# A change to a kernel

A Trainium2 kernel in raw Bass. Each change is traced through the code before it is run; then its result is given, and at the end why.

## The inputs

From the reference program:

~~~python
D_MODEL = 1024
BATCH = 1
SEQ = 512
DEPTH = 1
HEAD_DIM = 64
HEADS_PER_MIXER = 4
N_MIXERS = 4
N_HEADS = N_MIXERS * HEADS_PER_MIXER
MIX_WIDTH = HEADS_PER_MIXER * HEAD_DIM
Q_BLOCK = 128
IDX_HEADS = 8
IDX_DIM = 64
TOPK_KEYS_MAX = 256
DILATED_PAIRS = ((128, 1), (512, 4), (2048, 16))
MOBA_BLOCK = 256
MOBA_TOPK = 3
MOBA_QBLOCK = 64
N_EXPERTS = 16
N_GROUPS = 4
TOPK_GROUPS = 1
TOPK_EXPERTS = 2
D_EXPERT = 512
N_ADA = 6
DN_ALPHA = (2 * DEPTH) ** 0.25
DN_BETA = (8 * DEPTH) ** -0.25
LN_EPS = 1e-5
IN_SPLITS = (N_HEADS * HEAD_DIM, N_HEADS * HEAD_DIM, N_HEADS * HEAD_DIM,
             IDX_HEADS * IDX_DIM, IDX_DIM, IDX_HEADS, HEADS_PER_MIXER)
IN_COLS = sum(IN_SPLITS)
kernel_name = 'hybrid_gated_sparse_mixers_moe'
_drawn_inputs = setup_inputs
def setup_inputs(seed: int = 0) -> dict:
    key = jax.random.key(seed)
    ks = jax.random.split(key, 18)
    def nrm(k, shape, scale):
        return jax.random.normal(k, shape, jnp.float32) * scale
    return {
        'x': nrm(ks[0], (BATCH, SEQ, D_MODEL), 1.0),
        'c': nrm(ks[1], (BATCH, D_MODEL), 1.0),
        'w_in': nrm(ks[2], (DEPTH, D_MODEL, IN_COLS), D_MODEL ** -0.5),
        'b_forget': 2.0 + nrm(ks[3], (DEPTH, HEADS_PER_MIXER), 0.5),
        'w_branch': nrm(ks[4], (DEPTH, N_MIXERS, MIX_WIDTH, D_MODEL), MIX_WIDTH ** -0.5),
        'w_merge_gate': nrm(ks[5], (DEPTH, N_MIXERS, D_MODEL, D_MODEL), D_MODEL ** -0.5),
        'w_out': nrm(ks[6], (DEPTH, D_MODEL, D_MODEL), DN_BETA * D_MODEL ** -0.5),
        'w_ada': nrm(ks[7], (DEPTH, D_MODEL, N_ADA * D_MODEL), 0.5 * D_MODEL ** -0.5),
        'b_ada': nrm(ks[8], (DEPTH, N_ADA * D_MODEL), 0.02),
        'ln1_g': 1.0 + nrm(ks[9], (DEPTH, D_MODEL), 0.02),
        'ln1_b': nrm(ks[10], (DEPTH, D_MODEL), 0.02),
        'ln2_g': 1.0 + nrm(ks[11], (DEPTH, D_MODEL), 0.02),
        'ln2_b': nrm(ks[12], (DEPTH, D_MODEL), 0.02),
        'w_router': nrm(ks[13], (D_MODEL, N_EXPERTS), D_MODEL ** -0.5),
        'b_router': nrm(ks[14], (N_EXPERTS,), 0.01),
        'w_exp_gate': nrm(ks[15], (DEPTH, N_EXPERTS, D_MODEL, D_EXPERT), D_MODEL ** -0.5),
        'w_exp_up': nrm(ks[16], (DEPTH, N_EXPERTS, D_MODEL, D_EXPERT), D_MODEL ** -0.5),
        'w_exp_down': nrm(ks[17], (DEPTH, N_EXPERTS, D_EXPERT, D_MODEL), DN_BETA * D_EXPERT ** -0.5),
    }
def setup_inputs(seed=0):
    import zlib
    import numpy as np
    out = dict(_drawn_inputs(seed))
    spreads = {}
    factors = {}
    for name, (base, spread) in spreads.items():
        noise = np.random.default_rng([zlib.crc32(name.encode()), seed]).standard_normal(out[name].shape)
        drawn = base * np.exp(spread * noise) if base else spread * noise
        out[name] = jnp.asarray(drawn.astype(out[name].dtype))
    for name, factor in factors.items():
        out[name] = (out[name] * factor).astype(out[name].dtype)
    return out
~~~

## The kernel

This version passes the check below. Parts that the changes do not touch are left out, as marked.

~~~python
from contextlib import ExitStack
import numpy as np
import concourse.bass as bass
from concourse import mybir
F32 = mybir.dt.float32
ALU = mybir.AluOpType
ACT = mybir.ActivationFunctionType
AX_X = mybir.AxisListType.X
P = 128
S, D = 512, 1024
ST, KC = S // P, D // P
DH, HPM, MIXERS = 64, 4, 4
MW = DH * HPM
IH = 8
TOPK = min(256, S // 4)
E, DE, GROUPS = 16, 512, 4
FC = DE // P
OFF_Q, OFF_K, OFF_V = 0, D, 2 * D
OFF_QI = 3 * D
OFF_KI = OFF_QI + IH * DH
OFF_WI = OFF_KI + DH
EPS = 1e-5
ALPHA = 2 ** 0.25
SCALE = DH ** -0.5
CAP = P
MASKED = -1e30
TAKEN = -3e38
STEPS = HPM * ST
OFF = [P * i * (i + 1) // 2 for i in range(ST + 1)]
PACK = OFF[ST]
PJ0 = 6
PJN = 24
PJ_END = PJ0 + MIXERS * PJN
# ... lines 34 to 40 left out
    def pack(table):
        return np.concatenate([table[P * i:P * i + P, :P * i + P] for i in range(ST)], axis=1)
# ... lines 43 to 52 left out
def build(nc, a, out):
# ... lines 54 to 60 left out
    rows_dram = nc.dram_tensor("row_bias", [MIXERS, HPM, PACK], F32, kind="Internal").ap()
    x_slots = nc.dram_tensor("x_slots", [E * CAP, D], F32, kind="Internal").ap()
    y_slots = nc.dram_tensor("y_slots", [E * CAP, D], F32, kind="Internal").ap()
    with ExitStack() as ctx:
        def sb(name, shape):
            return ctx.enter_context(nc.sbuf_tensor(name, shape, F32))
        def sem(name):
            return ctx.enter_context(nc.semaphore(name))
        KB = 256
        arena = sb("arena", [P, 96 * KB])
        def part(start_kb, kb):
            return arena[:, start_kb * KB:(start_kb + kb) * KB]
        ring = part(0, 32).rearrange("p (s k n) -> p s k n", s=2, k=KC)
        early = part(32, 32).rearrange("p (s k n) -> p s k n", s=2, k=KC)
# ... lines 75 to 99 left out
        hidT = mask_t[:].rearrange("p a n -> p (a n)")[:, 0:2048].rearrange("p (c n) -> p c n", c=FC)
        silu_t = mask_t[:].rearrange("p a n -> p (a n)")[:, 2048:3072].rearrange("p (c n) -> p c n", c=2)
        room = mask_t[:].rearrange("p a n -> p (a n)")
        hselT = room[:, 0:1024].rearrange("p (k n) -> p k n", k=KC)
        sel_silu = room[:, 1024:1536]
        sel_hid = room[:, 1536:2048].rearrange("p (c n) -> p c n", c=FC)
        soft = sb("soft", [P, 8, 512])
        logit = soft[:, 0:2, :]
        prob = soft[:, 2:4, :]
        probT = soft[:, 4:6, :].rearrange("p s (c n) -> p s c n", c=ST)
        gated = soft[:, 6:8, :]
        x_sel = soft[:, 0:4, :].rearrange("p (s a) n -> p s (a n)", s=2)
        y_sel = soft[:, 4:8, :].rearrange("p (s a) n -> p s (a n)", s=2)
        y_pick = part(0, 32).rearrange("p (t c n) -> p t c n", t=ST, c=2)
        w_ki = soft[:, 6:8, :].rearrange("p a n -> p (a n)").rearrange("p (k n) -> p k n", k=KC)
        eye = sb("eye", [P, P])
        stage = sb("stage", [56, P])
        cols = sb("cols", [P, 56])
        ada_c = sb("ada_c", [P, 6, KC])
        w_if = sb("w_if", [P, KC, 12])
        w_r = sb("w_r", [P, KC, E])
# ... lines 121 to 141 left out
        slot_i = ctx.enter_context(nc.sbuf_tensor("slot_i", [P, 2 * ST], mybir.dt.uint32))
        most = sb("most", [P, 1])
        most_i = ctx.enter_context(nc.sbuf_tensor("most_i", [P, 1], mybir.dt.int32))
        ones = sb("ones", [P, P])
        before = sb("before", [P, P])
        one = {n: sb("o_" + n, [P, ST]) for n in ("a", "b")}
        banks = [ctx.enter_context(nc.psum_tensor(f"bank{i}", [P, 512], F32)) for i in range(8)]
        pj, sc_ps, tr_ps, o_ps = banks[0:2], banks[2:4], banks[4:6], banks[6:8]
# ... lines 150 to 153 left out
        ring_in = [sem("ring_in0"), sem("ring_in1")]
# ... lines 155 to 158 left out
        post_in = sem("post_in")
        xres_in = sem("xres_in")
        cols_t = sem("cols_t")
        cols_r = sem("cols_r")
        early_in = [sem("early_in0"), sem("early_in1")]
        diag_r = sem("diag_r")
        sc2_r = sem("sc2_r")
        rows_full = sem("rows_full")
        grow_r = sem("grow_r")
        ada1_c = sem("ada1_c")
        ada1_r = sem("ada1_r")
        ada2_c = sem("ada2_c")
        ada2_r = sem("ada2_r")
        pj_full = sem("pj_full")
        pj_free = [sem("pj_free0"), sem("pj_free1")]
        xt_full = sem("xt_full")
        h_ready = sem("h_ready")
        fl_full = sem("fl_full")
        fg_step = sem("fg_step")
        fg_ln = sem("fg_ln")
        ix_full = sem("ix_full")
# ... lines 180 to 214 left out
        ones_r = sem("ones_r")
# ... lines 216 to 247 left out
        def _(sp):
            def ring_load(slot, src):
                sp.dma_start(ring[:, slot], src).then_inc(ring_in[slot], 16)
            def ada_half(comp, half):
                return w_ada[:, :, bass.ds(comp * D + 512 * half, 512)]
            def qkv_load(m):
                for j, off in enumerate((OFF_Q, OFF_K, OFF_V)):
                    sp.dma_start(w_qkv[:, j], w_in[:, :, bass.ds(m * MW + off, MW)]).then_inc(qkv_in, 16)
            def gate_load(m, half):
                wg = w_gate_m[bass.ds(m, 1)].rearrange("o (k p) n -> p (o k) n", p=P)
                ring_load(half, wg[:, :, 512 * half:512 * half + 512])
            def row_load(n, j):
                sp.dma_start(row_b[:, j % 2], rows_dram[bass.ds(n, 1), j].partition_broadcast(P)
                             .rearrange("p o n -> p (o n)")).then_inc(row_in[j % 2], 16)
            def branch_load(m):
                sp.dma_start(w_br, w_branch[bass.ds(m, 1)].rearrange("o (k p) n -> p (o k) n", p=P)).then_inc(br_in, 16)
            sp.dma_start(stage[0:8, :], a["c"].rearrange("o (k p) -> (o k) p", p=P)).then_inc(small_in, 16)
            sp.dma_start(stage[8:56, :], a["b_ada"].rearrange("o (k p) -> (o k) p", p=P)).then_inc(small_in, 16)
            sp.dma_start(eye[:], a["eye"]).then_inc(small_in, 16)
            ring_load(0, ada_half(0, 0))
            ring_load(1, ada_half(0, 1))
            for half in range(2):
                sp.dma_start(early[:, half], ada_half(1, half)).then_inc(early_in[half], 16)
            sp.dma_start(tokens[:], x_dram).then_inc(x_in, 16)
            sp.dma_start(w_if[:], w_in[:, :, OFF_WI:OFF_WI + 12]).then_inc(qi_in, 16)
            sp.dma_start(b_f[:], a["b_forget"].rearrange("o h -> h o")).then_inc(qi_in, 16)
            sp.dma_start(w_ki[:, :, 0:DH], w_in[:, :, OFF_KI:OFF_KI + DH]).then_inc(qi_in, 16)
            sp.dma_start(w_ki[:, :, DH:P], w_in[:, :, OFF_KI:OFF_KI + DH]).then_inc(qi_in, 16)
            sp.dma_start(w_qi, w_in[:, :, OFF_QI:OFF_QI + 512]).then_inc(qi_in, 16)
            sp.wait_ge(ada1_c, 4)
            qkv_load(1)
            gate_load(1, 0)
            gate_load(1, 1)
            branch_load(1)
            for i in range(E * CAP // S):
                sp.dma_start(x_slots[S * i:S * i + S], a["x"][0]).then_inc(slots_init, 16)
            sp.dma_start(mask_t[:], a["masks"].rearrange("m p n -> p m n")).then_inc(masks_in, 16)
            sp.dma_start(rows_dram[0:2], a["alibi"][1:3]).then_inc(rows_out, 16)
            sp.dma_start(rows_dram[3], a["alibi"][0]).then_inc(rows_out, 16)
            sp.wait_ge(fg_step, 7)
            for i in range(ST):
                sp.dma_start(rows_dram[2, :, OFF[i]:OFF[i + 1]], fgs[:, 2, 0:P * i + P]).then_inc(rows_out, 16)
            sp.wait_ge(rows_out, 16 * (2 + ST))
            row_load(0, 0)
            row_load(0, 1)
            def rows_late(n):
                sp.wait_ge(bias_r, 4 * n + 1)
                row_load(n, 2)
                sp.wait_ge(bias_r, 4 * n + 2)
                row_load(n, 3)
            def next_loads(n, m):
                rows_late(n)
                sp.wait_ge(pj_full, PJN * n + PJ0 + 8)
                qkv_load(m)
                sp.wait_ge(bias_r, 4 * n + 3)
                row_load(n + 1, 0)
                sp.wait_ge(pj_full, PJN * n + PJ0 + 12)
                ring_load(0, ada_half(n + 2, 0))
                sp.wait_ge(bias_r, 4 * n + 4)
                row_load(n + 1, 1)
                sp.wait_ge(pj_full, PJN * n + PJ0 + 16)
                ring_load(1, ada_half(n + 2, 1))
                for half in range(2):
                    sp.wait_ge(ada2_c, 2 * n + 1 + half)
                    gate_load(m, half)
                sp.wait_ge(pj_full, PJN * n + PJ0 + 24)
                branch_load(m)
            with sp.Fori(0, 2) as n:
                next_loads(n, n + 2)
            next_loads(2, 0)
            rows_late(3)
            for half in range(2):
                sp.wait_ge(pj_full, PJN * 3 + PJ0 + 12 + 4 * half)
                ring_load(half, ada_half(5, half))
            for half in range(2):
                sp.wait_ge(ada2_c, 7 + half)
                ring_load(half, w_out[:, :, 512 * half:512 * half + 512])
            sp.wait_ge(pj_full, PJ_END)
            for row, (name, off) in enumerate((("ln1_g", 0), ("ln1_b", 0), ("ln2_g", 0), ("ln2_b", 0))):
                sp.dma_start(bc[:, 2 + row], a[name][0, off:off + D].partition_broadcast(P)).then_inc(post_in, 16)
            sp.dma_start(w_r[:], a["w_router"].rearrange("(k p) n -> p k n", p=P)).then_inc(post_in, 16)
            sp.dma_start(b_rb[:], a["b_router"].partition_broadcast(P)).then_inc(post_in, 16)
            sp.dma_start(rank[:], a["ranks"][0].partition_broadcast(P)).then_inc(post_in, 16)
            sp.dma_start(before[:], a["before"]).then_inc(post_in, 16)
            sp.wait_ge(pj_free[0], PJ_END // 2)
            sp.wait_ge(pj_free[1], PJ_END // 2)
            sp.dma_start(tokens[:], x_dram).then_inc(xres_in, 16)
            def up_load(slot, e):
                for dst, name in ((w_eg, "w_exp_gate"), (w_eu, "w_exp_up")):
                    src = a[name][0, bass.ds(e, 1)].rearrange("o (k p) n -> p (o k) n", p=P)
                    sp.dma_start(dst[slot], src).then_inc(gu_in[slot], 16)
            def down_load(slot, e):
                src = a["w_exp_down"][0, bass.ds(e, 1)].rearrange("o (k p) n -> p (o k) n", p=P)
                sp.dma_start(w_ed[slot], src).then_inc(dn_in[slot], 16)
# ... lines 342 to 355 left out
                sp.wait_ge(fin_r, t + 1)
                sp.dma_start(out_dram[:, t], tokens[:, t]).then_inc(out_done, 16)
            sp.wait_ge(out_done, 16 * ST)
        @block.tensor
        def _(pe):
            def take(use):
                if use >= 2:
                    pe.wait_ge(pj_free[use % 2], use // 2)
                return pj[use % 2]
            def columns(ps, w, col0):
                for c in range(4):
                    for k in range(KC):
                        mm = pe.matmul(ps[:, col0 + c:col0 + c + 1], w[:, k, c * P:c * P + P],
                                       cols[:, k:k + 1], start=(k == 0), stop=(k == KC - 1))
                return mm
            pe.wait_ge(small_in, 48)
            pe.transpose(tr_ps[0][:, 0:56], stage[:], eye[0:56, 0:56]).then_inc(cols_t, 1)
            pe.wait_ge(cols_r, 1)
            for half in range(2):
                pe.wait_ge(ring_in[half], 16)
                columns(sc_ps[1], ring[:, half], 4 * half).then_inc(ada1_c, 1)
            for half in range(2):
                pe.wait_ge(early_in[half], 16)
                columns(sc_ps[1], early[:, half], 8 + 4 * half).then_inc(ada1_c, 1)
            pe.wait_ge(x_in, 16)
            for k in range(KC):
                if k >= 2:
                    pe.wait_ge(h_ready, k - 1)
                for t in range(ST):
                    mm = pe.transpose(tr_ps[k % 2][:, t * P:t * P + P], tokens[:, t, k * P:k * P + P], eye[:])
                mm.then_inc(xt_full, 1)
            pe.wait_ge(h_ready, KC)
            pe.wait_ge(qi_in, 80)
            for use in range(5):
                lhs = w_qi[:, :, use * P:use * P + P] if use < 4 else w_ki
                ps = take(use)
                for k in range(KC):
# ... lines 393 to 408 left out
            for i in range(1, ST):
                for h in range(IH):
# ... lines 411 to 413 left out
                    pe.matmul(sc_ps[n % 2][:, 0:P * i + P], qiT[lo:lo + DH, h // 2, i * P:i * P + P],
                              kiT[lo:lo + DH, 0:P * i + P], start=True, stop=True).then_inc(ix_full, 1)
                    n += 1
            def mixer(n):
                half = PJ0 // 2 + PJN // 2 * n
                def bank(u):
                    pe.wait_ge(pj_free[u % 2], half + u // 2)
                    return pj[u % 2]
                pe.wait_ge(qkv_in, 48 * n + 48)
                for u in range(4):
                    ps = bank(u)
                    for k in range(KC):
                        mm = pe.matmul(ps[:], w_qkv[:, u // 2, k, (u % 2) * P:(u % 2) * P + P], hT[:, k, :],
                                       start=(k == 0), stop=(k == KC - 1))
                    mm.then_inc(pj_full, 1)
                for t in range(ST):
                    ps = bank(4 + t)
                    for k in range(KC):
                        mm = pe.matmul(ps[:, 0:MW], hT[:, k, t * P:t * P + P], w_qkv[:, 2, k, :],
                                       start=(k == 0), stop=(k == KC - 1))
                    mm.then_inc(pj_full, 1)
                def gate_half(s):
                    c = s // 2
                    if s % 8 == 0:
                        pe.wait_ge(ring_in[s // 8], 32 * n + 32)
                    ps = bank(8 + c) if s % 2 == 0 else pj[c % 2]
                    for k in range(4 * (s % 2), 4 * (s % 2) + 4):
                        mm = pe.matmul(ps[:], ring[:, c // 4, k, (c % 4) * P:(c % 4) * P + P], hT[:, k, :],
                                       start=(k == 0), stop=(k == KC - 1))
                    if s % 2:
                        mm.then_inc(pj_full, 1)
                def scores(s):
                    h, i = divmod(s, ST)
                    lo = DH * (h % 2)
                    if s < 2:
                        pe.wait_ge(ix_relu, IH * (ST - 1))
                    if s >= 2:
                        pe.wait_ge(logits_r, STEPS * n + s - 1)
                    pe.matmul(sc_ps[s % 2][:, 0:P * i + P], qT[lo:lo + DH, h // 2, i * P:i * P + P],
                              kT[lo:lo + DH, h // 2, 0:P * i + P], start=True, stop=True).then_inc(qk_full, 1)
                def turn(s):
                    pe.wait_ge(prob_r, STEPS * n + s + 1)
                    if s >= 2:
                        pe.wait_ge(probT_r, STEPS * n + s - 1)
                    for j in range(s % ST + 1):
                        mm = pe.transpose(tr_ps[s % 2][:, j * P:j * P + P], prob[:, s % 2, j * P:j * P + P], eye[:])
                    mm.then_inc(trans_full, 1)
                def values(s):
                    h, i = divmod(s, ST)
                    lo = DH * (h % 2)
                    pe.wait_ge(probT_r, STEPS * n + s + 1)
                    if s == 0:
                        pe.wait_ge(fg_step, 1)
                    for j in range(i + 1):
                        mm = pe.matmul(o_ps[h // 2][lo:lo + DH, i * P:i * P + P], v_t[:, j, h * DH:h * DH + DH],
                                       probT[:, s % 2, j, :], start=(j == 0), stop=(j == i))
                    mm.then_inc(pv_done, 1)
                pe.wait_ge(pj_free[0], half + 4)
                pe.wait_ge(pj_free[1], half + 4)
                for s in range(STEPS + 2):
                    if s < STEPS:
                        scores(s)
                        gate_half(s)
                    if 1 <= s <= STEPS:
                        turn(s - 1)
                    if s >= 2:
                        values(s - 2)
                for j in range(2):
                    pe.wait_ge(ring_in[j], 32 * n + 48)
                    columns(tr_ps[0], ring[:, j], 4 * j).then_inc(ada2_c, 1)
                pe.wait_ge(br_in, 16 * n + 16)
                pe.wait_ge(o_r, 2 * n + 2)
                for c in range(KC):
                    ps = bank(16 + c)
                    for k in range(2):
                        mm = pe.matmul(ps[:], w_br[:, k, c * P:c * P + P], oT[:, k, :], start=(k == 0), stop=(k == 1))
                    mm.then_inc(pj_full, 1)
                pe.wait_ge(ada2_r, n + 1)
            with pe.Fori(0, 3) as n:
                mixer(n)
            mixer(3)
            for j in range(4):
                pe.wait_ge(diag_r, KC * (j // 2) + KC)
                pe.wait_ge(ones_r, 1)
                if j >= 2:
                    pe.wait_ge(grow_r, j - 1)
                for c in range(4):
                    mm = pe.matmul(o_ps[j % 2][:, c * P:c * P + P], ones[:], diag[:, 4 * (j % 2) + c, :], start=True, stop=True)
                mm.then_inc(rows_full, 1)
            def out_proj(t):
                for half in range(2):
                    if t == 0:
                        pe.wait_ge(ring_in[half], 16 * 10)
                    ps = take(PJ_END + 2 * t + half)
                    for k in range(KC):
                        mm = pe.matmul(ps[:], mixedT[:, k, t * P:t * P + P], ring[:, half, k, :],
                                       start=(k == 0), stop=(k == KC - 1))
                    mm.then_inc(pj_full, 1)
# ... lines 512 to 526 left out
            def count(t):
                pe.wait_ge(count_r, t + 1)
                if t:
                    pe.wait_ge(ahead_r, t)
                for i in range(t, ST + 1 if t == ST - 1 else t + 1):
                    for j in range(min(i + 1, ST)):
                        mm = pe.matmul(sc_ps[1][:, E * i:E * i + E], before[:] if i == j else ones[:], r["m"][:, j, :],
                                       start=(j == 0), stop=(j == min(i, ST - 1)))
                mm.then_inc(count_full, 1)
# ... lines 536 to 567 left out
            def sel_turn(slot, turn):
                pe.wait_ge(sel_in[slot], 16 * turn + 16)
                for k in range(KC):
                    mm = pe.transpose(banks[k // 4][:, (k % 4) * P:(k % 4) * P + P], x_sel[:, slot, k * P:k * P + P], eye[:])
                mm.then_inc(selt_full, 1)
            def sel_expert(slot, turn, first=False, last=False):
# ... lines 574 to 576 left out
                for j, w in enumerate((w_eg[slot], w_eu[slot])):
                    ps = banks[2 + 2 * slot + j]
                    for f in range(FC):
                        for k in range(KC):
                            mm = pe.matmul(ps[:, f * P:f * P + P], w[:, k, f * P:f * P + P], hselT[:, k, :],
                                           start=(k == 0), stop=(k == KC - 1))
                    mm.then_inc(sel_up if j == 0 else gu_used, 1)
                if not last:
                    sel_turn(1 - slot, turn + slot)
# ... lines 586 to 589 left out
                for half in range(2):
                    for f in range(FC):
                        mm = pe.matmul(banks[6 + half][:], sel_hid[:, f, :], w_ed[slot][:, f, 512 * half:512 * half + 512],
                                       start=(f == 0), stop=(f == FC - 1))
                    mm.then_inc(sel_down if half == 0 else dn_used, 1)
            pe.wait_ge(most_r, 1)
            most_pe = pe.value_load(most_i[0:1, 0:1], min_val=0, max_val=S)
# ... lines 597 to 613 left out
        def _(act):
            act.wait_ge(ada1_r, 1)
            for k in range(KC):
                act.wait_ge(xt_full, k + 1)
                act.activation(hT[:, k, :], tr_ps[k % 2][:], ACT.Identity, bias=ada_c[:, 0, k:k + 1],
                               scale=ada_c[:, 1, k:k + 1]).then_inc(h_ready, 1)
            for use in range(5):
                act.wait_ge(pj_full, use + 1)
# ... lines 622 to 636 left out
            def mixer(n):
                base = PJ0 + PJN * n
                half = PJ0 // 2 + PJN // 2 * n
                for u in range(8):
                    act.wait_ge(pj_full, base + u + 1)
                    if u < 4:
                        dst, src = (qT, kT)[u // 2][:, u % 2, :], pj[u % 2][:]
                    else:
                        dst, src = v_t[:, u - 4, :], pj[u % 2][:, 0:MW]
                    act.activation(dst, src, ACT.Copy).then_inc(pj_free[u % 2], 1)
                for s in range(STEPS + 1):
                    b, w = s % 2, P * (s % ST) + P
                    if s < STEPS:
                        act.wait_ge(npeak_r, STEPS * n + s + 1)
                        if s >= 2:
                            act.wait_ge(trans_full, STEPS * n + s - 1)
                        act.activation(prob[:, b, 0:w], logit[:, b, 0:w], ACT.Exp, bias=npeak[:, b:b + 1],
                                       accum_out=rsum[:, b:b + 1]).then_inc(exp_r, 1)
                    if s >= 1:
                        b, w = (s - 1) % 2, P * ((s - 1) % ST) + P
                        act.wait_ge(rinv_r, STEPS * n + s)
                        act.activation(prob[:, b, 0:w], prob[:, b, 0:w], ACT.Copy, scale=rinv[:, b:b + 1])\
                           .then_inc(prob_r, 1)
                    if s % 2 == 0 and s:
                        c = s // 2 - 1
                        act.wait_ge(pj_full, base + 9 + c)
                        act.activation(gates[:, c, :], pj[c % 2][:], ACT.Copy).then_inc(pj_free[c % 2], 1)
                act.wait_ge(pj_free[0], half + 8)
                act.wait_ge(pj_free[1], half + 8)
                act.activation(gates[:, :, :], gates[:, :, :], ACT.Sigmoid).then_inc(gates_r, 1)
# ... lines 667 to 670 left out
            for t in range(ST):
                for k in range(KC):
                    if k % 4 == 0:
                        act.wait_ge(h2t_full, 2 * t + k // 4 + 1)
                    act.activation(hT[:, k, t * P:t * P + P], tr_ps[k // 4][:, (k % 4) * P:(k % 4) * P + P], ACT.Identity,
                                   bias=ada_c[:, 3, k:k + 1], scale=ada_c[:, 4, k:k + 1]).then_inc(h2_ready, 1)
                act.wait_ge(route_full, t + 1)
                act.activation(r["score"][:, t, :], sc_ps[0][:, 0:E], ACT.Sigmoid).then_inc(sig_r, 1)
            x_rows = x_slots.rearrange("(e p) n -> p e n", p=P)
            y_rows = y_slots.rearrange("(e p) n -> p e n", p=P)
            def sel_load(slot, e):
                act.dma_start(x_sel[:, slot], x_rows[:, bass.ds(e, 1), :].rearrange("p o n -> p (o n)")).then_inc(sel_in[slot], 16)
            def sel_expert(slot, turn, last=False):
                e = 2 * turn + slot
                act.wait_ge(sel_up, e + 1)
                act.activation(sel_silu, banks[2 + 2 * slot][:], ACT.Silu).then_inc(sel_silu_r, 1)
                if not last:
                    act.wait_ge(selt_full, e + 1)
                    sel_load(slot, e + 2)
                act.wait_ge(y_sel_r, 2 * e + 2)
                act.dma_start(y_rows[:, bass.ds(e, 1), :].rearrange("p o n -> p (o n)"), y_sel[:, slot]).then_inc(y_out[slot], 16)
            act.wait_ge(most_r, 1)
            most_act = act.value_load(most_i[0:1, 0:1], min_val=0, max_val=S)
# ... lines 694 to 700 left out
            with act.Else():
# ... lines 702 to 704 left out
                with act.Fori(0, E // 2 - 1) as g:
                    for slot in range(2):
                        sel_expert(slot, g)
                sel_expert(0, E // 2 - 1, last=True)
                sel_expert(1, E // 2 - 1, last=True)
                for slot in range(2):
                    act.wait_ge(y_out[slot], 16 * E // 2)
        @block.vector
        def _(dve):
            dve.wait_ge(cols_t, 1)
            dve.tensor_copy(cols[:], tr_ps[0][:, 0:56]).then_inc(cols_r, 1)
            dve.wait_ge(cols_r, 1)
            dve.wait_ge(ada1_c, 4)
            dve.tensor_tensor(ada_c[:, 0, :], sc_ps[1][:, 0:8], cols[:, 8:16], ALU.add)
            dve.scalar_tensor_tensor(out=ada_c[:, 1, :], in0=sc_ps[1][:, 8:16], scalar=1.0, in1=cols[:, 16:24],
                                     op0=ALU.add, op1=ALU.add).then_inc(ada1_r, 1)
            dve.wait_ge(fl_full, 1)
            dve.tensor_scalar(fgs[:, 0, :], o_ps[0][0:HPM, :], b_f[:], None, ALU.add).then_inc(fg_step, 1)
            dve.wait_ge(fg_step, 1)
            dve.scalar_tensor_tensor(out=fgs[:, 1, :], in0=fgs[:, 0, :], scalar=-1.0, in1=fgs[:, 0, :],
                                     op0=ALU.mult, op1=ALU.max).then_inc(fg_step, 1)
            dve.tensor_scalar(fgs[:, 2, :], fgs[:, 0, :], 0.0, None, ALU.min).then_inc(fg_step, 1)
            dve.wait_ge(pj_full, 6)
            dve.tensor_scalar(wi_t[:].rearrange("p t h -> p (t h)"), pj[1][:, 0:ST * IH], IH ** -0.5 * DH ** -0.5, None,
# ... lines 729 to 737 left out
            dve.wait_ge(fg_step, 6)
            dve.tensor_scalar(fgs[:, 2, :], fgs[:, 0, :], -1.0 / SCALE, None, ALU.mult).then_inc(fg_step, 1)
            dve.wait_ge(zero_r, 1)
            dve.wait_ge(pj_free[1], 3)
            dve.wait_ge(masks_in, 16)
            n = 0
            for i in range(1, ST):
                w = P * i + P
                for h in range(IH):
                    dve.wait_ge(ix_relu, n + 1)
                    wi = wi_t[:, i, h:h + 1]
                    if h == 0:
                        dve.tensor_scalar(score[:, i - 1, 0:w], logit[:, n % 2, 0:w], wi, None, ALU.mult).then_inc(ix_acc, 1)
                    else:
                        dve.wait_ge(ix_acc, n)
# ... lines 753 to 759 left out
            def topk(n):
                dve.tensor_copy(work, score[:, bass.ds(n, 1), :].rearrange("p o n -> p (o n)")).then_inc(topk_step, 1)
                for i in range(TOPK // 8):
                    dve.wait_ge(topk_step, 2 * i + 1)
                    dve.max(best8[:], work).then_inc(topk_step, 1)
                    dve.wait_ge(topk_step, 2 * i + 2)
                    dve.match_replace(work, best8[:], work, TAKEN).then_inc(topk_step, 1)
                dve.wait_ge(topk_step, TOPK // 4 + 1)
                dve.tensor_scalar(score[:, bass.ds(n, 1), :].rearrange("p o n -> p (o n)"), work, TAKEN / 2, MASKED,
                                  ALU.is_gt, ALU.mult).then_inc(topk_done, 1)
                dve.sem_clear(topk_step)
            def mixer(n):
                base = PJ0 + PJN * n
                for s in range(STEPS + 2):
                    if s < STEPS:
                        h, i = divmod(s, ST)
                        b, w = s % 2, P * i + P
                        dve.wait_ge(qk_full, STEPS * n + s + 1)
                        if i == 0:
                            dve.wait_ge(bias_r, HPM * n + h + 1)
                        if s >= 2:
                            dve.wait_ge(exp_r, STEPS * n + s - 1)
                        dve.memset(dve_waits[:, s:s + 1], 0.0)
                        dve.tensor_tensor_reduce(logit[:, b, 0:w], sc_ps[b][:, 0:w], bias_t[:, h % 2, OFF[i]:OFF[i + 1]],
                                                 SCALE, TAKEN, ALU.add, ALU.max, peak[:, b:b + 1]).then_inc(logits_r, 1)
                        dve.wait_ge(logits_r, STEPS * n + s + 1)
                        dve.tensor_scalar(npeak[:, b:b + 1], peak[:, b:b + 1], -1.0, None, ALU.mult).then_inc(npeak_r, 1)
                    if 1 <= s <= STEPS:
                        b = (s - 1) % 2
                        dve.wait_ge(exp_r, STEPS * n + s)
                        dve.reciprocal(rinv[:, b:b + 1], rsum[:, b:b + 1]).then_inc(rinv_r, 1)
                    if s >= 2:
                        j = s - 2
                        b, w = j % 2, P * (j % ST) + P
                        dve.wait_ge(trans_full, STEPS * n + j + 1)
                        if j >= 2:
                            dve.wait_ge(pv_done, STEPS * n + j - 1)
                        dve.tensor_copy(probT[:, b].rearrange("p c n -> p (c n)")[:, 0:w], tr_ps[b][:, 0:w]).then_inc(probT_r, 1)
                    if s == 10:
                        dve.wait_ge(pv_done, STEPS * n + 8)
                        dve.tensor_copy(oT[:, 0, :], o_ps[0][:]).then_inc(o_r, 1)
                dve.wait_ge(pv_done, STEPS * n + 16)
                dve.tensor_copy(oT[:, 1, :], o_ps[1][:]).then_inc(o_r, 1)
                dve.wait_ge(ada2_c, 2 * n + 2)
                dve.tensor_tensor(ada_c[:, bass.ds(n + 2, 1), :].rearrange("p o k -> p (o k)"), tr_ps[0][:, 0:KC],
                                  cols[:, bass.ds(KC * n + 3 * KC, KC)], ALU.add).then_inc(ada2_r, 1)
                dve.wait_ge(gates_r, n + 1)
                for c in range(KC):
                    dve.wait_ge(pj_full, base + 17 + c)
                    if c >= 2:
                        dve.wait_ge(mixed_r, KC * n + c - 1)
                    dve.tensor_tensor(gated[:, c % 2, :], pj[c % 2][:], gates[:, c, :], ALU.mult).then_inc(pj_free[c % 2], 1)
            with dve.Fori(0, 3) as n:
                topk(n)
                mixer(n)
            mixer(3)
            dve.wait_ge(ada2_r, MIXERS)
            for k in range(KC):
                dve.tensor_scalar(diag[:, k, :], eye[:], ada_c[:, 2, k:k + 1], None, ALU.mult).then_inc(diag_r, 1)
            dve.tensor_scalar(ada_c[:, 4, :], ada_c[:, 4, :], 1.0, None, ALU.add).then_inc(sc2_r, 1)
            for j in range(4):
                dve.wait_ge(rows_full, j + 1)
                dve.tensor_copy(bc[:, j // 2, 512 * (j % 2):512 * (j % 2) + 512], o_ps[j % 2][:]).then_inc(grow_r, 1)
                if j == 1:
                    for k in range(KC):
                        dve.tensor_scalar(diag[:, k, :], eye[:], ada_c[:, 5, k:k + 1], None, ALU.mult).then_inc(diag_r, 1)
            def layer_norm(t, turn):
                at = 2 * (ST * turn + t)
                for half in range(2):
                    dve.bn_stats(stats[:, t, half, :], tokens[:, t, 512 * half:512 * half + 512]).then_inc(ln_step, 1)
                dve.wait_ge(ln_step, at + 2)
                dve.bn_aggr(mv[:, t, :], stats[:, t].rearrange("p a b -> p (a b)")).then_inc(var_r, 1)
                dve.wait_ge(rstd_r, ST * turn + t + 1)
                dve.tensor_scalar(tokens[:, t, :], tokens[:, t, :], mv[:, t, 0:1], rstd[:, t:t + 1],
                                  ALU.subtract, ALU.mult).then_inc(norm_r, 1)
            def residual(t):
                for half in range(2):
                    n = 2 * t + half
                    span = slice(512 * half, 512 * half + 512)
                    dve.wait_ge(pj_full, PJ_END + 1 + n)
                    dve.tensor_tensor(gated[:, half, :], pj[half][:], bc[:, 0, span], ALU.mult).then_inc(pj_free[half], 1)
                    dve.wait_ge(pj_free[half], PJ_END // 2 + 1 + t)
                    dve.scalar_tensor_tensor(out=tokens[:, t, span], in0=tokens[:, t, span], scalar=ALPHA,
                                             in1=gated[:, half, :], op0=ALU.mult, op1=ALU.add).then_inc(res_step, 1)
                dve.wait_ge(res_step, 2 * t + 2)
                layer_norm(t, 0)
            step = [0]
            def link(ins):
                step[0] += 1
                ins.then_inc(rt, 1)
                dve.wait_ge(rt, step[0])
            def first_best(dst, src, peak_t, tmp, ranks):
                link(dve.tensor_reduce(peak_t, src, AX_X, ALU.max))
                link(dve.scalar_tensor_tensor(out=tmp, in0=src, scalar=peak_t, in1=ranks, op0=ALU.is_equal, op1=ALU.mult))
                link(dve.tensor_reduce(peak_t, tmp, AX_X, ALU.max))
                link(dve.tensor_scalar(dst, tmp, peak_t, None, ALU.is_equal))
            def by_group(v):
                return v.rearrange("p (g j) -> p g j", g=GROUPS)
# ... lines 858 to 885 left out
            def place(t):
                biased, v_, s1, s2 = (r[k][:, t, :] for k in ("biased", "v", "s1", "s2"))
                dve.wait_ge(count_full, t + 1)
                if t == ST - 1:
                    link(dve.tensor_reduce(most[:], sc_ps[1][:, ST * E:ST * E + E], AX_X, ALU.max))
                    dve.tensor_copy(most_i[:], most[:]).then_inc(most_r, 1)
                dve.tensor_tensor(biased, sc_ps[1][:, E * t:E * t + E], rank[:, GROUPS + E:], ALU.add).then_inc(ahead_r, 1)
                dve.wait_ge(ahead_r, t + 1)
                for c, chosen in enumerate((s1, s2)):
                    link(dve.tensor_tensor(v_, biased, chosen, ALU.mult))
                    link(dve.tensor_reduce(slot_f[:, c, t:t + 1], v_, AX_X, ALU.add))
                dve.tensor_copy(slot_i[:, 2 * t:2 * t + 2], slot_f[:, :, t]).then_inc(slots_r, 1)
# ... lines 898 to 908 left out
            def sel_hsel(e_done):
                dve.wait_ge(selt_full, e_done)
                for k in range(KC):
                    dve.tensor_scalar(hselT[:, k, :], banks[k // 4][:, (k % 4) * P:(k % 4) * P + P],
                                      ada_c[:, 4, k:k + 1], ada_c[:, 3, k:k + 1], ALU.mult, ALU.add).then_inc(hsel_r, 1)
            def sel_expert(slot, turn, first=False, last=False):
                e = 2 * turn + slot
# ... lines 916 to 964 left out
                    dve.scalar_tensor_tensor(out=tokens[:, t, :], in0=y_pick[:, t, 0, :], scalar=wt[:, 0, t:t + 1],
                                             in1=tokens[:, t, :], op0=ALU.mult, op1=ALU.add).then_inc(y_step, 1)
                    dve.wait_ge(y_step, t + 1)
                    dve.scalar_tensor_tensor(out=tokens[:, t, :], in0=y_pick[:, t, 1, :], scalar=wt[:, 1, t:t + 1],
                                             in1=tokens[:, t, :], op0=ALU.mult, op1=ALU.add).then_inc(res_step, 1)
                    dve.wait_ge(res_step, 2 * ST + t + 1)
                    layer_norm(t, 1)
        @block.gpsimd
        def _(pool):
            pool.wait_ge(pj_full, 4)
            pool.memset(mixedT[:], 0.0).then_inc(mixed_zero, 1)
            pool.memset(minus_half[:], -0.5).then_inc(half_r, 1)
            pool.memset(ones[:], 1.0).then_inc(ones_r, 1)
            pool.wait_ge(mixed_zero, 1)
            pool.wait_ge(half_r, 1)
            pool.wait_ge(masks_in, 16)
            def mixer(n, indexer):
                half = PJ0 // 2 + PJN // 2 * n
                for j in range(HPM):
                    pool.wait_ge(row_in[j % 2], 16 * (2 * n + j // 2 + 1))
                    if j >= 2:
                        pool.wait_ge(logits_r, STEPS * n + ST * (j - 1))
                    if not indexer:
                        pool.tensor_tensor(pool_waits[:, j:j + 1], minus_half[:], minus_half[:], ALU.add)
                        pool.tensor_tensor(bias_t[:, j % 2, :], row_b[:, j % 2, :],
                                           mask_t[:, bass.ds(n, 1), :].rearrange("p o n -> p (o n)"), ALU.add)\
                            .then_inc(bias_r, 1)
                        continue
                    if j == 0:
                        pool.wait_ge(topk_done, ST - 1)
                    pool.tensor_tensor(bias_t[:, j % 2, 0:P], row_b[:, j % 2, 0:P], mask_t[:, 1, 0:P], ALU.add)
                    for i in range(1, ST):
                        ins = pool.tensor_tensor(bias_t[:, j % 2, OFF[i]:OFF[i + 1]], row_b[:, j % 2, OFF[i]:OFF[i + 1]],
                                                 score[:, i - 1, 0:P * i + P], ALU.add)
                    ins.then_inc(bias_r, 1)
                for c in range(KC):
                    pool.wait_ge(pj_free[c % 2], half + 9 + c // 2)
                    pool.tensor_tensor(mixedT[:, c, :], mixedT[:, c, :], gated[:, c % 2, :], ALU.add).then_inc(mixed_r, 1)
                pool.wait_ge(mixed_r, KC * n + KC)
# ... lines 1004 to 1006 left out
            def root(t, turn):
                pool.wait_ge(var_r, ST * turn + t + 1)
                pool.tensor_scalar(rstd[:, t:t + 1], mv[:, t, 1:2], EPS, None, ALU.add).then_inc(eps_r, 1)
                pool.wait_ge(eps_r, ST * turn + t + 1)
                pool.tensor_tensor(rstd[:, t:t + 1], rstd[:, t:t + 1], minus_half[:], ALU.pow).then_inc(rstd_r, 1)
            def gain(t, turn, done):
                pool.wait_ge(norm_r, ST * turn + t + 1)
                pool.tensor_tensor(tokens[:, t, :], tokens[:, t, :], bc[:, 2 + 2 * turn, :], ALU.mult).then_inc(gain_r, 1)
                pool.wait_ge(gain_r, ST * turn + t + 1)
                pool.tensor_tensor(tokens[:, t, :], tokens[:, t, :], bc[:, 3 + 2 * turn, :], ALU.add).then_inc(done, 1)
# ... lines 1017 to 1022 left out
            def scatter(t):
                pool.wait_ge(slots_r, t + 1)
                for c in range(2):
                    pool.indirect_dma_start(x_slots, bass.IndirectOffsetOnAxis(slot_i[:, 2 * t + c:2 * t + c + 1], 0),
                                            tokens[:, t, :], None, bounds_check=E * CAP - 1, oob_is_err=False)\
                        .then_inc(scattered, 16)
# ... lines 1029 to 1035 left out
            with pool.Else():
                pool.wait_ge(scattered, 16 * 2 * ST)
                pool.wait_ge(h2t_full, 2 * ST)
                for t in range(ST):
                    pool.tensor_scalar(tokens[:, t, :], tokens[:, t, :], ALPHA, None, ALU.mult).then_inc(alpha_r, 1)
                for slot in range(2):
                    pool.wait_ge(y_out[slot], 16 * E // 2)
# ... lines 1043 to 1053 left out
INPUTS = ["x", "c", "w_in", "b_forget", "w_branch", "w_merge_gate", "w_out", "w_ada", "b_ada", "ln1_g", "ln1_b",
          "ln2_g", "ln2_b", "w_router", "b_router", "w_exp_gate", "w_exp_up", "w_exp_down"]
def kernel(**inputs):
    import concourse.bacc as bacc
    from concourse.bass_utils import run_bass_kernel_spmd
    nc = bacc.Bacc("TRN2", target_bir_lowering=False, num_devices=1)
    arrays = {name: np.ascontiguousarray(inputs[name]) for name in INPUTS}
    arrays.update(constants())
    aps = {name: nc.dram_tensor("in_" + name, v.shape, F32, kind="ExternalInput").ap() for name, v in arrays.items()}
    out = nc.dram_tensor("out_x", (1, S, D), F32, kind="ExternalOutput").ap()
    build(nc, aps, out)
    result = run_bass_kernel_spmd(nc, [{"in_" + name: v for name, v in arrays.items()}], core_ids=[0])
    return result.results[0]["out_x"]
~~~

## The check

Each version is built for the chip and then run in the instruction-level simulator with its race detector on. The run must end, and the outputs must be finite and agree with the reference within bounds. A version can fail by a data race, a semaphore race, a deadlock, NaN or inf, wrong values, a read of memory that it has not written, or a refusal by the build. The simulator fills memory that was never written with NaN and refuses most reads of bytes that still belong to an earlier tile.

## Change 1, to the kernel above

~~~diff
--- before.py
+++ after.py
@@ -106,6 +106,7 @@
         soft = sb("soft", [P, 8, 512])
         logit = soft[:, 0:2, :]
         prob = soft[:, 2:4, :]
+        ada_sum = soft[:, 0:4, :].rearrange("p (m a) n -> p m (a n)", m=2)
         probT = soft[:, 4:6, :].rearrange("p s (c n) -> p s c n", c=ST)
         gated = soft[:, 6:8, :]
         x_sel = soft[:, 0:4, :].rearrange("p (s a) n -> p s (a n)", s=2)
@@ -165,8 +166,10 @@
         sc2_r = sem("sc2_r")
         rows_full = sem("rows_full")
         grow_r = sem("grow_r")
+        ada1_s = sem("ada1_s")
         ada1_c = sem("ada1_c")
         ada1_r = sem("ada1_r")
+        ada2_s = sem("ada2_s")
         ada2_c = sem("ada2_c")
         ada2_r = sem("ada2_r")
         pj_full = sem("pj_full")
@@ -274,11 +277,15 @@
             sp.dma_start(w_ki[:, :, 0:DH], w_in[:, :, OFF_KI:OFF_KI + DH]).then_inc(qi_in, 16)
             sp.dma_start(w_ki[:, :, DH:P], w_in[:, :, OFF_KI:OFF_KI + DH]).then_inc(qi_in, 16)
             sp.dma_start(w_qi, w_in[:, :, OFF_QI:OFF_QI + 512]).then_inc(qi_in, 16)
-            sp.wait_ge(ada1_c, 4)
+            for half in range(2):
+                sp.wait_ge(ada1_s, KC + KC * half)
+                ring_load(half, ada_half(2, half))
+            sp.wait_ge(ada1_s, 4 * KC)
             qkv_load(1)
-            gate_load(1, 0)
-            gate_load(1, 1)
             branch_load(1)
+            for half in range(2):
+                sp.wait_ge(ada2_s, KC + KC * half)
+                gate_load(1, half)
             for i in range(E * CAP // S):
                 sp.dma_start(x_slots[S * i:S * i + S], a["x"][0]).then_inc(slots_init, 16)
             sp.dma_start(mask_t[:], a["masks"].rearrange("m p n -> p m n")).then_inc(masks_in, 16)
@@ -302,25 +309,22 @@
                 sp.wait_ge(bias_r, 4 * n + 3)
                 row_load(n + 1, 0)
                 sp.wait_ge(pj_full, PJN * n + PJ0 + 12)
-                ring_load(0, ada_half(n + 2, 0))
+                ring_load(0, ada_half(n + 3, 0))
                 sp.wait_ge(bias_r, 4 * n + 4)
                 row_load(n + 1, 1)
                 sp.wait_ge(pj_full, PJN * n + PJ0 + 16)
-                ring_load(1, ada_half(n + 2, 1))
-                for half in range(2):
-                    sp.wait_ge(ada2_c, 2 * n + 1 + half)
-                    gate_load(m, half)
+                ring_load(1, ada_half(n + 3, 1))
                 sp.wait_ge(pj_full, PJN * n + PJ0 + 24)
                 branch_load(m)
+                for half in range(2):
+                    sp.wait_ge(ada2_s, 2 * KC * n + 3 * KC + KC * half)
+                    gate_load(m, half)
             with sp.Fori(0, 2) as n:
                 next_loads(n, n + 2)
             next_loads(2, 0)
             rows_late(3)
             for half in range(2):
                 sp.wait_ge(pj_full, PJN * 3 + PJ0 + 12 + 4 * half)
-                ring_load(half, ada_half(5, half))
-            for half in range(2):
-                sp.wait_ge(ada2_c, 7 + half)
                 ring_load(half, w_out[:, :, 512 * half:512 * half + 512])
             sp.wait_ge(pj_full, PJ_END)
             for row, (name, off) in enumerate((("ln1_g", 0), ("ln1_b", 0), ("ln2_g", 0), ("ln2_b", 0))):
@@ -362,21 +366,19 @@
                 if use >= 2:
                     pe.wait_ge(pj_free[use % 2], use // 2)
                 return pj[use % 2]
-            def columns(ps, w, col0):
-                for c in range(4):
-                    for k in range(KC):
-                        mm = pe.matmul(ps[:, col0 + c:col0 + c + 1], w[:, k, c * P:c * P + P],
-                                       cols[:, k:k + 1], start=(k == 0), stop=(k == KC - 1))
+            def columns(ps, part_sums, col0):
+                for c in range(KC):
+                    mm = pe.matmul(ps[:, col0 + c:col0 + c + 1], part_sums[:, c * P:c * P + P], ones[:, 0:1],
+                                   start=True, stop=True)
                 return mm
             pe.wait_ge(small_in, 48)
             pe.transpose(tr_ps[0][:, 0:56], stage[:], eye[0:56, 0:56]).then_inc(cols_t, 1)
+            pe.wait_ge(ones_r, 1)
             pe.wait_ge(cols_r, 1)
-            for half in range(2):
-                pe.wait_ge(ring_in[half], 16)
-                columns(sc_ps[1], ring[:, half], 4 * half).then_inc(ada1_c, 1)
-            for half in range(2):
-                pe.wait_ge(early_in[half], 16)
-                columns(sc_ps[1], early[:, half], 8 + 4 * half).then_inc(ada1_c, 1)
+            for m in range(2):
+                pe.wait_ge(ada1_s, 2 * KC * (m + 1))
+                mm = columns(sc_ps[1], ada_sum[:, m], KC * m)
+            mm.then_inc(ada1_c, 1)
             pe.wait_ge(x_in, 16)
             for k in range(KC):
                 if k >= 2:
@@ -432,10 +434,12 @@
                         mm = pe.matmul(ps[:, 0:MW], hT[:, k, t * P:t * P + P], w_qkv[:, 2, k, :],
                                        start=(k == 0), stop=(k == KC - 1))
                     mm.then_inc(pj_full, 1)
+                pe.wait_ge(ada2_s, 2 * KC * (n + 1))
+                columns(tr_ps[0], ada_sum[:, 0], 0).then_inc(ada2_c, 1)
                 def gate_half(s):
                     c = s // 2
                     if s % 8 == 0:
-                        pe.wait_ge(ring_in[s // 8], 32 * n + 32)
+                        pe.wait_ge(ring_in[s // 8], 32 * n + 48)
                     ps = bank(8 + c) if s % 2 == 0 else pj[c % 2]
                     for k in range(4 * (s % 2), 4 * (s % 2) + 4):
                         mm = pe.matmul(ps[:], ring[:, c // 4, k, (c % 4) * P:(c % 4) * P + P], hT[:, k, :],
@@ -453,6 +457,8 @@
                               kT[lo:lo + DH, h // 2, 0:P * i + P], start=True, stop=True).then_inc(qk_full, 1)
                 def turn(s):
                     pe.wait_ge(prob_r, STEPS * n + s + 1)
+                    if s == 0:
+                        pe.wait_ge(ada2_r, n + 1)
                     if s >= 2:
                         pe.wait_ge(probT_r, STEPS * n + s - 1)
                     for j in range(s % ST + 1):
@@ -478,9 +484,6 @@
                         turn(s - 1)
                     if s >= 2:
                         values(s - 2)
-                for j in range(2):
-                    pe.wait_ge(ring_in[j], 32 * n + 48)
-                    columns(tr_ps[0], ring[:, j], 4 * j).then_inc(ada2_c, 1)
                 pe.wait_ge(br_in, 16 * n + 16)
                 pe.wait_ge(o_r, 2 * n + 2)
                 for c in range(KC):
@@ -488,7 +491,6 @@
                     for k in range(2):
                         mm = pe.matmul(ps[:], w_br[:, k, c * P:c * P + P], oT[:, k, :], start=(k == 0), stop=(k == 1))
                     mm.then_inc(pj_full, 1)
-                pe.wait_ge(ada2_r, n + 1)
             with pe.Fori(0, 3) as n:
                 mixer(n)
             mixer(3)
@@ -714,7 +716,22 @@
             dve.wait_ge(cols_t, 1)
             dve.tensor_copy(cols[:], tr_ps[0][:, 0:56]).then_inc(cols_r, 1)
             dve.wait_ge(cols_r, 1)
-            dve.wait_ge(ada1_c, 4)
+            def ada_products(dst, w, half, sem_s, at):
+                span = dst[:, 512 * half:512 * half + 512]
+                for k in range(KC):
+                    if k:
+                        dve.wait_ge(sem_s, at + k)
+                        dve.scalar_tensor_tensor(out=span, in0=w[:, k, :], scalar=cols[:, k:k + 1], in1=span,
+                                                 op0=ALU.mult, op1=ALU.add).then_inc(sem_s, 1)
+                    else:
+                        dve.tensor_scalar(span, w[:, k, :], cols[:, k:k + 1], None, ALU.mult).then_inc(sem_s, 1)
+            for half in range(2):
+                dve.wait_ge(ring_in[half], 16)
+                ada_products(ada_sum[:, 0], ring[:, half], half, ada1_s, KC * half)
+            for half in range(2):
+                dve.wait_ge(early_in[half], 16)
+                ada_products(ada_sum[:, 1], early[:, half], half, ada1_s, KC * (2 + half))
+            dve.wait_ge(ada1_c, 1)
             dve.tensor_tensor(ada_c[:, 0, :], sc_ps[1][:, 0:8], cols[:, 8:16], ALU.add)
             dve.scalar_tensor_tensor(out=ada_c[:, 1, :], in0=sc_ps[1][:, 8:16], scalar=1.0, in1=cols[:, 16:24],
                                      op0=ALU.add, op1=ALU.add).then_inc(ada1_r, 1)
@@ -768,8 +785,15 @@
                 dve.tensor_scalar(score[:, bass.ds(n, 1), :].rearrange("p o n -> p (o n)"), work, TAKEN / 2, MASKED,
                                   ALU.is_gt, ALU.mult).then_inc(topk_done, 1)
                 dve.sem_clear(topk_step)
+            def ada_turn(n):
+                for half in range(2):
+                    dve.wait_ge(ring_in[half], 32 * n + 32)
+                    ada_products(ada_sum[:, 0], ring[:, half], half, ada2_s, 2 * KC * n + KC * half)
             def mixer(n):
                 base = PJ0 + PJN * n
+                dve.wait_ge(ada2_c, n + 1)
+                dve.tensor_tensor(ada_c[:, bass.ds(n + 2, 1), :].rearrange("p o k -> p (o k)"), tr_ps[0][:, 0:KC],
+                                  cols[:, bass.ds(KC * n + 3 * KC, KC)], ALU.add).then_inc(ada2_r, 1)
                 for s in range(STEPS + 2):
                     if s < STEPS:
                         h, i = divmod(s, ST)
@@ -800,9 +824,6 @@
                         dve.tensor_copy(oT[:, 0, :], o_ps[0][:]).then_inc(o_r, 1)
                 dve.wait_ge(pv_done, STEPS * n + 16)
                 dve.tensor_copy(oT[:, 1, :], o_ps[1][:]).then_inc(o_r, 1)
-                dve.wait_ge(ada2_c, 2 * n + 2)
-                dve.tensor_tensor(ada_c[:, bass.ds(n + 2, 1), :].rearrange("p o k -> p (o k)"), tr_ps[0][:, 0:KC],
-                                  cols[:, bass.ds(KC * n + 3 * KC, KC)], ALU.add).then_inc(ada2_r, 1)
                 dve.wait_ge(gates_r, n + 1)
                 for c in range(KC):
                     dve.wait_ge(pj_full, base + 17 + c)
@@ -810,8 +831,10 @@
                         dve.wait_ge(mixed_r, KC * n + c - 1)
                     dve.tensor_tensor(gated[:, c % 2, :], pj[c % 2][:], gates[:, c, :], ALU.mult).then_inc(pj_free[c % 2], 1)
             with dve.Fori(0, 3) as n:
+                ada_turn(n)
                 topk(n)
                 mixer(n)
+            ada_turn(3)
             mixer(3)
             dve.wait_ge(ada2_r, MIXERS)
             for k in range(KC):
@@ -971,10 +994,10 @@
                     layer_norm(t, 1)
         @block.gpsimd
         def _(pool):
+            pool.memset(ones[:], 1.0).then_inc(ones_r, 1)
             pool.wait_ge(pj_full, 4)
             pool.memset(mixedT[:], 0.0).then_inc(mixed_zero, 1)
             pool.memset(minus_half[:], -0.5).then_inc(half_r, 1)
-            pool.memset(ones[:], 1.0).then_inc(ones_r, 1)
             pool.wait_ge(mixed_zero, 1)
             pool.wait_ge(half_r, 1)
             pool.wait_ge(masks_in, 16)
~~~

### Trace

1. The hunks, in order.
- `ada_sum` is a new view of `soft[:, 0:4, :]`. Slot 0 covers the bytes of `logit`, slot 1 those of `prob`.
- New semaphores `ada1_s` and `ada2_s`.
- SP start-up: `ring` is reloaded with `ada_half(2, half)` behind `ada1_s`. `qkv_load(1)` waits for `ada1_s` at 32. `gate_load(1, half)` moves behind `ada2_s`. `x_slots`, `mask_t` and `rows_dram` loads stay after it.
- SP `next_loads`: the ada component becomes `n + 3`, and gate loads wait on `ada2_s` after `branch_load`. The tail loses `ada_half(5)`, and `w_out` waits on `pj_full` only.
- PE `columns` takes 128-row sums against `ones[:, 0:1]`. PE waits for `ones_r`, then `ada1_s`, and `ada1_c` now counts 1.
- PE mixer: ada columns go to `tr_ps[0]` before the steps, gate waits become `32 * n + 48`, and `turn(0)` waits for `ada2_r`. The tail block goes.
- DVE: `ada_products` at start, `ada_turn(n)` before `topk(n)`, and the `ada_c` add at the head of `mixer`.
- Pool: the `ones` memset comes first.

2. Start-up arithmetic. DVE waits `ring_in[0]` at 16 and issues 8 products, so `ada1_s` goes 1 to 8; the second half takes it to 16, and the two early halves to 24 and 32. Each k > 0 waits `at + k`: for half 0, k = 1 waits 1 and k = 7 waits 7; for early half 1, `at` = 24 and k = 7 waits 31. Every in-place read of `span` therefore follows its write. `cols` is read after `cols_r` at 1.

3. Is the ring overwritten too early? SP waits `ada1_s` at 8 before loading slot 0 and at 16 before slot 1. Those values are reached only when all eight products of that half have completed, so the slot's reads are over. `ring_in[0]` goes 16 to 32 only after DVE's wait at 16 has passed, so that wait has one meaning. `qkv_load(1)` waits for 32, which covers all reads of `early`.

4. Are the operands of `columns` written and legal? `ones` is written by the first Pool instruction, with nothing before it, and PE waits `ones_r` at 1. PE waits 16 for m = 0 and 32 for m = 1. The matmul takes a [128, 128] stationary and a [128, 1] moving operand, writing one column of `sc_ps[1]`; 16 columns are filled, each a single `start=True` group. DVE reads columns 0:8 and 8:16 after `ada1_c` at 1, which sits on the last matmul. PE completes matmuls in program order, so that increment covers all sixteen. The sum over partitions of the per-partition products is the former contraction.

5. Can a later writer of `logit` or `prob` meet these reads? The indexer's scores are PE matmuls issued after `columns`, and DVE reads `logit` behind `ix_relu`, so the activation output comes after the column reads. The writing activation is in left-out lines, but PE's order already places its input after them.

6. Now the moved gate loads. SP runs, in order:
`sp.wait_ge(ada1_s, 4 * KC)`, `qkv_load(1)`, `branch_load(1)`, then
`sp.wait_ge(ada2_s, KC + KC * half)` with `gate_load(1, half)`,
and only then the four `x_slots` copies and `sp.dma_start(mask_t[:], ...).then_inc(masks_in, 16)`.
So SP needs `ada2_s` at 8 and then 16 before it issues the mask load. Who increments `ada2_s`? The only printed source is `ada_turn(n)`, through `ada_products(..., ada2_s, ...)`. Its first trip adds 16, exactly what SP wants for both halves.

7. Where does DVE reach `ada_turn(0)`? It is the first call in `with dve.Fori(0, 3) as n`. Ahead of that loop in DVE's program come the forget-gate chain, then
`dve.wait_ge(zero_r, 1)`, `dve.wait_ge(pj_free[1], 3)`, `dve.wait_ge(masks_in, 16)`,
and the whole indexer loop over `i` and `h`. DVE therefore cannot start `ada_turn(0)` until `masks_in` is 16.

8. Is there another source of `masks_in`? In the printed code the increment occurs once, on SP's mask DMA. The other occurrences are waits on DVE and Pool. A left-out line could hold another use, but the diff adds none. The diff's own new text contains no early `ada2_s` increment either. Before the change the same mask load followed `gate_load(1, 0)` and `gate_load(1, 1)`, gated only by `ada1_c` at 4, so DVE's wait was met without DVE reaching its loop.

9. The state when everything stops. `ring_in[0]` and `ring_in[1]` reach 32, `ada1_s` is 32, `ada2_s` is 0 and `masks_in` is 0. SP stands at `wait_ge(ada2_s, 8)`. DVE stands at `wait_ge(masks_in, 16)` at the latest. Pool, after its memsets, also stands at `masks_in` 16. SP's queue is one program, so the mask DMA cannot pass the wait ahead of it. PE and ACT have indexer work but nothing that raises either semaphore in the printed lines; `mixer(0)` on PE waits `ada2_s` at 16. The cycle is SP waits for DVE, and DVE waits for SP, on every schedule.

10. The remaining places, briefly.
- In steady state, SP for n = 0 waits `ada2_s` at 24 and 32, the halves of `ada_turn(1)`. That needs `ring_in` at 64, made of loads ada0, ada2, gate1, ada3: 16, 32, 48, 64. DVE asks `32 * 1 + 32` = 64, and PE gates ask 48 for n = 0 and 80 for n = 1. These agree.
- `ada_turn(3)` asks 128: the eighth load is `ada_half(5)`, from `next_loads(2, 0)`, as `n + 3` = 5. The gate load makes 144 and `w_out` makes 160, matching `16 * 10`.
- `ada_turn(n + 1)` writes the bytes of `logit` while ACT may have read them in mixer n; DVE waited `exp_r` for every step, so this closes.
- `tr_ps[0]` is rewritten by `turn(0)` only after `ada2_r` at `n + 1`.
- PE's new columns in `tr_ps[0]` for n + 1 follow DVE's last `probT` copy, through `pv_done` and `o_r`.
None of these is reached before the stop.

11. Weighing. The data movement and counts look consistent, and no unordered access was found in the part that runs before the stop. The circular wait of steps 6 to 9 is certain: `masks_in` needs SP past `ada2_s` 16, and `ada2_s` needs DVE past `masks_in` 16. The forecast is a deadlock in the start-up phase, before the indexer's first DVE step. The left-out bodies could alter this only through an unseen increment of one of these two semaphores.

Verdict before the run: it deadlocks (chance of passing: 2 in 100).

### Result

The version deadlocked.

~~~text
DeadlockException: Deadlock detected!
simulate(): machine quiescent with 41 timeline(s) still parked — deadlock:
  Core 0: DVE waits for SP, SP waits for DVE.
  The program has branches, so an instruction said to be still to come may never run.
  Core 0: DVE is stuck at I-3195 (EventSemap
~~~

## Trying a fix

Steps 6 to 9 found this fault. "DVE waits for SP" is the `masks_in` wait at 16, and "SP waits for DVE" is the `ada2_s` wait at 8. I-3195 belongs to DVE, likely its `masks_in` wait; the message is cut inside "EventSemap".

~~~diff
--- before.py
+++ after.py
@@ -284,7 +284,4 @@
             qkv_load(1)
             branch_load(1)
-            for half in range(2):
-                sp.wait_ge(ada2_s, KC + KC * half)
-                gate_load(1, half)
             for i in range(E * CAP // S):
                 sp.dma_start(x_slots[S * i:S * i + S], a["x"][0]).then_inc(slots_init, 16)
@@ -298,4 +295,7 @@
             row_load(0, 0)
             row_load(0, 1)
+            for half in range(2):
+                sp.wait_ge(ada2_s, KC + KC * half)
+                gate_load(1, half)
             def rows_late(n):
                 sp.wait_ge(bias_r, 4 * n + 1)
~~~

SP now issues the mask and row loads before it waits for `ada2_s`. With the mask load issued, DVE can reach `ada_turn(0)`; SP's `fg_step` wait at 7 is met by DVE's instructions ahead of its `masks_in` wait. The `ring_in` counts stay 32, then 48, and the gates arrive before `rows_late(0)`. The main risk is an unprinted alias: `work` is written by `topk` before PE has confirmed its read of `ada_sum`. Later mixers also run for the first time. Chance of passing: 82 in 100.

The patched version passed the check.

The pass confirms that SP and DVE no longer wait in a circle, and that `topk` does no harm to `ada_sum`, a risk guessed from the left-out `work`. It settles nothing about the chip. The patch cures the fault, and both ada reloads keep their early place. Two phrases need correcting: "the gates arrive before `rows_late(0)`" holds for their issue only, and "Later mixers" leaves out `mixer(0)`, which had not run either.

## Why change 1 failed

The deciding rule comes from the code: each engine's program runs its waits in order, and here both are unsatisfiable. Before the change the two gate loads stood ahead of the mask load as well, but behind `ada1_c` at 4, which PE reached without `masks_in`. A chip would hang too: the Trainium skill's page on debugging hangs lists an unsatisfiable set of semaphore waits as a cause. Not run on a chip.

The trace in hindsight. The forecast was right, and by the real cause; steps 6 and 7 decided it. The recount of step 10 holds: the eighth ring load, `ada_half(5)`, brings each `ring_in` to 128, the next gate load to 144 and `w_out` to 160.

Step 5 leaned on left-out activation lines, and step 8 allowed for an unseen source of `masks_in`; the deadlock between SP and DVE settles the second doubt. The patched version keeps the steady-state waits that step 10 traced, and its pass agrees with them.

To carry over. When a load is put behind a semaphore that another engine raises late in its program, list every load queued after it on the same issuing engine and check that the other engine needs none of them before it reaches that increment.
